# A change to a kernel

A Trainium2 kernel in raw Bass. Each change is traced through the code before it is run; then its result is given, and at the end why.

## The inputs

From the reference program:

~~~python
D_MODEL = 1024
BATCH = 1
SEQ = 256
DEPTH = 2
HEAD_DIM = 64
RWKV_DIM = 3 * D_MODEL // 8
CONV_DIM = D_MODEL // 4
ATTN_DIM = D_MODEL - RWKV_DIM - CONV_DIM
RWKV_HEADS = RWKV_DIM // HEAD_DIM
CONV_GROUPS = CONV_DIM // HEAD_DIM
ATTN_HEADS = ATTN_DIM // HEAD_DIM
DECAY_LORA = 32
ICLR_LORA = 32
VRES_LORA = 16
GATE_LORA = 64
RWKV_IN = 3 * RWKV_DIM + DECAY_LORA + ICLR_LORA + GATE_LORA
CONV_IN = 3 * CONV_DIM
ATTN_IN = 3 * ATTN_DIM
N_IN = RWKV_IN + CONV_IN + ATTN_IN
CONV_WIDTH = 3
DILATED_PATTERNS = ((128, 1), (512, 4), (2048, 16))
ATTN_BLOCK = 128
DIL_SPAN = ATTN_BLOCK * 16
ROPE_THETA = 10000.0
D_FF = 3584
N_EXPERTS = 8
TOP_K = 2
MOE_BLOCK = 128
N_DENSE = (DEPTH + 1) // 2
N_MOE = DEPTH // 2
NORM_EPS = 1e-6
GN_EPS = 64e-5
kernel_name = 'hybrid_rwkv7_shortconv_dilatedattn_moe'
~~~

The reference program's inputs, by name, type and shape:

~~~text
x: float32 [1, 256, 1024]
mix_norm: float32 [2, 1024]
w_in: float32 [2, 1024, 3200]
tshift_mu: float32 [2, 1280]
vres_w_in: float32 [1, 1024, 16]
vres_mu: float32 [1, 16]
vres_v0: float32 [1, 384]
vres_v2: float32 [1, 16, 384]
decay_w0: float32 [2, 384]
decay_w2: float32 [2, 32, 384]
iclr_a0: float32 [2, 384]
iclr_a2: float32 [2, 32, 384]
gate_g2: float32 [2, 64, 384]
k_k: float32 [2, 384]
k_a: float32 [2, 384]
r_k: float32 [2, 6, 64]
ln_x_w: float32 [2, 384]
ln_x_b: float32 [2, 384]
conv_w: float32 [2, 3, 256]
conv_out_norm: float32 [2, 4, 64]
q_norm: float32 [2, 64]
k_norm: float32 [2, 64]
attn_out_norm: float32 [2, 6, 64]
w_o: float32 [2, 1024, 1024]
ffn_norm: float32 [2, 1024]
dense_wg: float32 [1, 1024, 3584]
dense_wu: float32 [1, 1024, 3584]
dense_wd: float32 [1, 3584, 1024]
router: float32 [1, 1024, 8]
moe_wg: float32 [1, 8, 1024, 3584]
moe_wu: float32 [1, 8, 1024, 3584]
moe_wd: float32 [1, 8, 3584, 1024]
~~~

## The kernel

This version passes the check below. Parts that the changes do not touch are left out, as marked.

~~~python
from contextlib import ExitStack
import numpy as np
import concourse.bass as bass
from concourse import mybir
F32 = mybir.dt.float32
F32R = mybir.dt.float32r
I32 = mybir.dt.int32
U32 = mybir.dt.uint32
U8 = mybir.dt.uint8
ALU = mybir.AluOpType
ACT = mybir.ActivationFunctionType
AX = mybir.AxisListType
P = 128
D = 1024
T = 256
L = 2
KT = D // P
RW = 384
NRT = RW // P
HEADS = 6
HD = 64
# ... lines 22 to 24 left out
NE = 8
C = 64
NC = T // C
# ... lines 28 to 33 left out
PIECES = 4
# ... lines 35 to 47 left out
PARAM_COLS = {}
# ... lines 49 to 52 left out
    PARAM_COLS[_name] = (_at, _n)
    _at += _n
N_PARAM = _at
# ... lines 56 to 58 left out
        at, n = CONST_COLS[name]
# ... lines 60 to 76 left out
    bias = np.where(seen > 0, np.log(np.maximum(seen, 1)), -1e30)
# ... lines 78 to 91 left out
    for lev in range(6):
# ... lines 93 to 97 left out
def decoder_trunk(nc, x, consts, masks, params, lora, vres_v2, w_in, w_o, dense_wg, dense_wu, dense_wd,
                  router, gains, moe_wg, moe_wu, moe_wd, h_rows, out):
    with ExitStack() as ctx:
        def sem(name):
            return ctx.enter_context(nc.semaphore(name))
        ring = ctx.enter_context(nc.sbuf_tensor("ring", [P, SLOTS, HALF], F32))
        ARENA = 26220
        arena = ctx.enter_context(nc.sbuf_tensor("arena", [P, ARENA], F32))
        mask8 = ctx.enter_context(nc.sbuf_tensor("mask8", [P, 12 * C], U8))
        EXTRA = 3072
        spare = ctx.enter_context(nc.sbuf_tensor("spare", [P, EXTRA], F32))
# ... lines 109 to 116 left out
        acts_hi = ctx.enter_context(nc.sbuf_tensor("acts_hi", [P, KT * T], F32R))
        acts_lo = ctx.enter_context(nc.sbuf_tensor("acts_lo", [P, KT * T], F32R))
        da_hi = ctx.enter_context(nc.sbuf_tensor("da_hi", [P, 4 * T], F32R))
        da_lo = ctx.enter_context(nc.sbuf_tensor("da_lo", [P, 4 * T], F32R))
        pair_parts = ctx.enter_context(nc.sbuf_tensor("pair_parts", [P, 8 * NE], F32R))
        psum = ctx.enter_context(nc.psum_tensor("bank", [P, 8, 512], F32))
        bank = [psum[:, b, :] for b in range(8)]
        h_hi, h_lo = (a[:, :].rearrange("p (k t) -> p k t", k=KT) for a in (acts_hi, acts_lo))
# ... lines 125 to 134 left out
        keep = Region(arena[:, :], ARENA)
        cst = keep.take(N_CONST)
        prm = keep.take(L * N_PARAM)
# ... lines 138 to 142 left out
        small = keep.take(320)
        rms, eps, gn_eps = small[:, 300:302], small[:, 302:303], small[:, 303:304]
        conv_rms = small[:, 304:312]
        x_sums, root_of = small[:, 312:314], small[:, 314:315]
        top_gap = small[:, 160:162]
        phase = keep.at
        pT = keep.take(22 * T).rearrange("p (k t) -> p k t", k=22)
        v_att = keep.take(2 * RW).rearrange("p (b n) -> p b n", b=2)
        v_first = keep.take(NRT * T).rearrange("p (i t) -> p i t", i=NRT)
        w65 = keep.take(NRT * NC * (C + 1)).rearrange("p (i c t) -> p i c t", i=NRT, c=NC)
# ... lines 153 to 157 left out
        inv_w, a_gate, tmp1, tmp2 = [g.rearrange("p (i t) -> p i t", i=NRT) for g in gram]
        g_gate = keep.take(NRT * T).rearrange("p (i t) -> p i t", i=NRT)
        bonus = keep.take(NRT * T).rearrange("p (i t) -> p i t", i=NRT)
# ... lines 161 to 163 left out
        state = arena[:, keep.at - 2 * T:keep.at - 2 * T + NRT * HD].rearrange("p (i v) -> p i v", i=NRT)
# ... lines 165 to 180 left out
        extra = Region(spare[:, :], EXTRA)
        tok_a = extra.take(2 * RW)
        tok_v = extra.take(2 * RW)
# ... lines 184 to 189 stand in the diff
        u_tok, y_cross, y_tok = lv, lt, p1
        moe = Region(arena[:, phase:ARENA], ARENA - phase)
# ... lines 192 to 194 left out
        token_gate = pair_parts[:, :].rearrange("p (b e n) -> p b e n", b=2, e=NE)
# ... lines 196 to 215 left out
        def const(name, rows=P):
            at, n = CONST_COLS[name]
            return cst[0:rows, at:at + n]
        def param(l, name, i=0):
            at = l * N_PARAM + PARAM_COLS[name][0] + i
            return prm[:, at:at + 1]
        def spread(ap, n):
            return ap.rearrange("p (a m) -> p a m", a=1).to_broadcast([ap.shape[0], n, ap.shape[1]])
        def stretch(ap, n):
            return ap.rearrange("p (m a) -> p m a", a=1).to_broadcast([ap.shape[0], ap.shape[1], n])
# ... lines 226 to 264 left out
        pc_free = sem("pc_free")
# ... lines 266 to 276 left out
        conv_kept = sem("conv_kept")
        conv_root = sem("conv_root")
        conv_ready = sem("conv_ready")
        conv_spread = sem("conv_spread")
        conv_out = sem("conv_out")
        conv_high = sem("conv_high")
# ... lines 283 to 288 left out
        unit_done = sem("unit_done")
        pv_kept = sem("pv_kept")
        unit_kept = sem("unit_kept")
# ... lines 292 to 294 left out
        lora_done = sem("lora_done")
# ... lines 296 to 301 stand in the diff
        hs_root = sem("hs_root")
# ... lines 303 to 305 left out
        bonus_in = sem("bonus_in")
        bonus_sum = sem("bonus_sum")
        bonus_ready = sem("bonus_ready")
        rw_ready = sem("rw_ready")
# ... lines 310 to 337 left out
        st_ready = sem("st_ready")
# ... lines 339 to 352 left out
        o_ready = sem("o_ready")
        on_root = sem("on_root")
# ... lines 355 to 362 left out
        da_ready = sem("da_ready")
# ... lines 364 to 405 left out
        pool_step = sem("pool_step")
# ... lines 407 to 413 stand in the diff
            for place, ch in enumerate(CHUNKS):
                mine = [("cm", n) for n in range(4 * ch, 4 * ch + 4) if n < 22]
                if ch == 5:
                    mine += [("va", 0), ("va", 1)]
                if ch == 6:
# ... lines 419 to 430 stand in the diff
        WO_ORDER = (3, 4, 5, 6, 7, 0, 1, 2)
        DENSE0 = 4 * len(SPLIT_IN) + KT
# ... lines 433 to 435 left out
        def bank_place(l, u):
# ... lines 437 to 445 left out
        def kept(l, kind, n):
            return UNIT0[l] + [u[1:3] for u in units(l)].index((kind, n)) + 1
# ... lines 448 to 466 left out
        slot_of, count_of, before = [], [], []
# ... lines 468 to 561 left out
        def _(pool):
            pool_steps = [0]
            def then(ins):
                pool_steps[0] += 1
                ins.then_inc(pool_step, 1)
                pool.wait_ge(pool_step, pool_steps[0])
# ... lines 568 to 584 left out
            def add_swapped(l):
                pool.wait_ge(rope_ready, l + 1)
                for r0 in range(0, P, HD):
                    for a, b in ((r0, r0 + HD // 2), (r0 + HD // 2, r0)):
                        pool.dma_start(pT[a:a + HD // 2, 16:22, :], sq_qk[b:b + HD // 2, :, :],
# ... lines 590 to 598 stand in the diff
                pool.wait_ge(k_kept, 2 * l + 2)
                for n, mask in ((1, "strict"), (3, "incl")):
                    pool.tensor_tensor(by_six(gram[n]), by_six(gram[n]), spread(const(mask), 2 * HEADS),
# ... lines 602 to 646 left out
        def _(pe):
            def mm(out_, lhsT, rhs, start=True, stop=True):
                return pe.matmul(out_, lhsT, rhs, start=start, stop=stop)
# ... lines 650 to 697 left out
            def head_sum(n, tiles, b):
                for t in by_group(n, len(tiles)):
                    r0 = SEL_STEP * group_of(n, t)
                    first = t == min(v for v in range(len(tiles)) if group_of(n, v) == group_of(n, t))
# ... lines 702 to 708 stand in the diff
                pe.wait_ge(hs_root, n + 1)
                for t in by_group(n, n_tiles):
                    g = group_of(n, t)
                    at = (t // 2 if n % 2 else t % 2) * T
                    rows = slice(SEL_STEP * g, SEL_STEP * g + SEL_ROWS)
                    ins = mm(bank[banks[g]][:, at:at + T], selout[rows, t, :], head_rn[rows, :])
                    if last_of_group(n, t, n_tiles):
                        ins.then_inc(hs_bc, 1)
            def project(l, place, kind, n, first, final, u):
                ch = CHUNKS[place]
# ... lines 719 to 726 left out
                if kind == "vres":
# ... lines 728 to 730 left out
                    last.then_inc(unit_done, 1)
                    return
                for k in range(KT):
                    w = half_cols(slot_of[ns[k // 4]])[:, k % 4, :]
                    if first and ch in SPLIT_IN and k % 2 == 0:
                        pe.wait_ge(lo_ready, IN0[l, ch] + k // 2 + 1)
                    if ch in SPLIT_IN:
# ... lines 738 to 743 stand in the diff
                    else:
                        wide = P + VRES if l else P
                        last = mm(b[:, 0:wide], hT[:, k, n * P:(n + 1) * P], w[:, 0:wide], k == 0, k == KT - 1)
                last.then_inc(unit_done, 1)
            def project_together(l, ch, mine, us0, hooks):
                for q in range(PIECES):
                    pe.wait_ge(lo_ready, IN0[l, ch] + q + 1)
# ... lines 751 to 754 left out
                    for i in range(2):
# ... lines 756 to 769 left out
                        for m, (kind, n) in enumerate(mine):
                            b, at, _ = bank_place(l, us0 + m)
                            o = bank[b][:, at:at + T]
                            first, final = k == 0 and m % 2 == 0, k == KT - 1
# ... lines 774 to 810 left out
            def recurrence(l):
                kT, vT = pT[:, 3:6, :], pT[:, 6:9, :]
# ... lines 813 to 837 left out
                    return last
# ... lines 839 to 845 stand in the diff
                last.then_inc(gram_done, 1)
                for h, c in pairs_of((0, 1)):
# ... lines 848 to 853 stand in the diff
                pe.wait_ge(unit_kept, UNIT0[l] + N_UNITS[l])
# ... lines 855 to 974 left out
                pe.wait_ge(st_ready, 3 * l + 2)
# ... lines 976 to 989 stand in the diff
                out_tile(l, 0, range(KT)).then_inc(pc_free, 1)
                turn_output(l)
                out_tile(l, 1, range(KT)).then_inc(pc_free, 1)
                out_tile(l, 2, range(KT)).then_inc(pc_free, 1)
# ... lines 994 to 1001 left out
                out_tile(l, 3, range(KT)).then_inc(pc_free, 1)
# ... lines 1003 to 1014 stand in the diff
                qT, kT = pT[:, 16:19, :], pT[:, 19:22, :]
                a = HEADS * l + h
# ... lines 1017 to 1039 left out
            def times_v(l, h):
                a = HEADS * l + h
                pe.wait_ge(tp_kept, a + 1)
                cols = slice(h * HD, (h + 1) * HD)
                mm(bank[3][:, 384:448], probs_t[:, 0:P], v_att[:, 0, cols])
                mm(bank[3][:, 448:512], probs_t[:, P:2 * P], v_att[:, 0, cols], True, False)
                mm(bank[3][:, 448:512], probs_t[:, 2 * P:3 * P], v_att[:, 1, cols], False, True).then_inc(pv_done, 1)
# ... lines 1047 to 1070 left out
            for l in range(L):
# ... lines 1072 to 1075 left out
                def lora_wa():
# ... lines 1077 to 1080 left out
                def lora_g():
                    pe.wait_ge(lora_kept, LORA0[l] + 1)
                    lora_products(l, (("g", (4, 5)),))
                def lora_v():
                    if l:
# ... lines 1086 to 1092 stand in the diff
                    if ch in TOGETHER:
                        if unit[3]:
# ... lines 1095 to 1100 left out
                        head_sum(2 * l, [sq_qk[:, i, :] for i in range(6)], 4)
                    if at == ("cm", 7):
# ... lines 1103 to 1117 stand in the diff
                    for m in (2 * j, 2 * j + 1):
                        out_tile(l, 6, (m,))
# ... lines 1120 to 1122 left out
                    else:
                        last.then_inc(pc_free, 2)
# ... lines 1125 to 1317 left out
        def _(act):
            steps = [0]
            def then(ins):
                steps[0] += 1
                ins.then_inc(act_step, 1)
                act.wait_ge(act_step, steps[0])
            def copy(o, i, **kw):
                return act.activation(o, i, ACT.Copy, **kw)
# ... lines 1326 to 1329 left out
            def split_in(l, ch, pieces=range(4)):
                for q in pieces:
                    n = halves[("in", l, ch, q // 2)]
                    if q % 2 == 0:
                        act.wait_ge(ring_in[slot_of[n]], count_of[n])
                    act.wait_ge(pc_free, IN0[l, ch] + q + 1)
                    copy(w_hi[:, q, :], ring[:, slot_of[n], q % 2 * PIECE:(q % 2 + 1) * PIECE]).then_inc(hi_ready, 1)
            def split_out(l, i):
                k = WO_ORDER[i]
                n = halves[("o", l, k // 2, 0)]
                act.wait_ge(ring_in[slot_of[n]], count_of[n])
                act.wait_ge(pc_free, WO0[l] + i + 1)
                copy(w_hi[:, i % 4, :], ring[:, slot_of[n], k % 2 * PIECE:(k % 2 + 1) * PIECE]).then_inc(hi_ready, 1)
# ... lines 1343 to 1364 left out
            def first_norm():
# ... lines 1366 to 1384 left out
                split_in(0, 4, range(3, 4))
            def root(n):
# ... lines 1387 to 1398 stand in the diff
                    if l:
                        copy(pv_tok[:, n, :], b[:, P:P + VRES]).then_inc(pv_kept, 1)
                    ins = copy(v_att[:, n, 2 * P:3 * P], b[:, 0:P])
                ins.then_inc(unit_kept, 1)
            def keep_pair(l, ch, kind, n):
                act.wait_ge(pc_free, PIECES + IN0[l, ch] + PIECES)
                b = bank[bank_place(l, [v[1:3] for v in units(l)].index((kind, n)))[0]][:, :]
                b = b.rearrange("p (n t) -> p n t", n=2)
                copy(pT[:, n:n + 2, :] if kind == "cm" else v_att[:, 0:2, 0:2 * P], b).then_inc(unit_kept, 2)
            def keep_lora(l, n, o, banks, func, bias):
                act.wait_ge(lora_done, LORA0[l] + (2, 2, 3, 4)[n])
                for i in range(NRT):
                    src = bank[banks[i // 2]][:, i % 2 * T:i % 2 * T + T]
                    if bias:
                        last = act.activation(o[:, i, :], src, func, bias=param(l, bias, i))
                    else:
                        last = copy(o[:, i, :], src)
                last.then_inc(lora_kept, 1)
            def recurrence(l):
# ... lines 1418 to 1435 left out
                for lev in range(1, 6):
# ... lines 1437 to 1449 left out
                    if lev == 5:
                        for u in range(2):
# ... lines 1452 to 1457 stand in the diff
                    copy(lv[:, u * RW:(u + 1) * RW], bank[u][:, 0:RW]).then_inc(lv_kept, 1)
# ... lines 1459 to 1461 left out
                copy(u_tok[0:C, 0:RW], bank[4][0:C, 0:RW])
                copy(p1[C:P, 0:RW], bank[4][C:P, 0:RW]).then_inc(p1_kept, 1)
# ... lines 1464 to 1469 stand in the diff
                    copy(y_cross[q:q + C, u * RW:(u + 1) * RW].rearrange("p (i e d) -> p e i d", i=NRT, e=2),
                         psum[q:q + C, 0:2, 0:NRT * HD].rearrange("p e (i d) -> p e i d", i=NRT)).then_inc(
                             yc_kept, 1)
                keep_cross(1)
# ... lines 1474 to 1493 stand in the diff
                                   scale=param(l, "out_g", i)).then_inc(att_out, 1)
                act.wait_ge(gn_var, l + 1)
                act.activation(small[:, 64:76], small[:, 64:76], ACT.Sqrt, bias=gn_eps, scale=1.0 / HD).then_inc(gn_root, 1)
# ... lines 1497 to 1528 left out
            def split(kind, j, at1, pieces=range(4)):
                for q in pieces:
                    c = 4 * place_of[(kind, j)] + q
                    h = c // 2
                    if q % 2 == 0:
                        act.wait_ge(ring_in[e_slot[h]], at1 * (16 * FILLS) + e_count[h])
                    act.wait_ge(pc_free, at1 * PIECES_E + (MOE0 + c + 1))
                    raw = ring[:, e_slot[h], c % 2 * PIECE:(c % 2 + 1) * PIECE]
                    copy(w_hi[:, q, :], raw).then_inc(hi_ready, 1)
            for l in range(L):
# ... lines 1539 to 1554 left out
                act.activation(sq_qk, pT[:, 16:22, :], ACT.Square).then_inc(qk_sq, 1)
# ... lines 1556 to 1559 left out
                if l:
# ... lines 1561 to 1567 stand in the diff
                act.activation(lora_in[64:128, :], lora_in[64:128, :], ACT.Sigmoid).then_inc(lora_act, 1)
                split_in(l, 0, range(3, 4))
                split_in(l, 1, range(0, 1))
                act.wait_ge(params_in, 16)
# ... lines 1572 to 1594 stand in the diff
                    split("g", 0, 0, range(0, 2))
# ... lines 1596 to 1599 left out
                    act.activation(rms, rms, ACT.Sqrt, bias=eps, scale=1.0 / D).then_inc(rt_ready, 1)
# ... lines 1601 to 1638 left out
                def gathered(at1):
                    for f in range(2):
                        act.wait_ge(ga_done, at1 * 2 + (f + 1))
                        copy(xg_hi[:, f * CW:(f + 1) * CW], bank[1 + 2 * f][:, :]).then_inc(ga_kept, 1)
# ... lines 1643 to 1694 left out
        def _(dve):
            steps = [0]
            def then(ins):
                steps[0] += 1
                ins.then_inc(dve_step, 1)
                dve.wait_ge(dve_step, steps[0])
# ... lines 1701 to 1703 left out
            def split_in(l, ch, pieces=range(4)):
                for q in pieces:
                    n = halves[("in", l, ch, q // 2)]
                    dve.wait_ge(hi_ready, IN0[l, ch] + q + 1)
                    TT(w_lo[:, q, :], ring[:, slot_of[n], q % 2 * PIECE:(q % 2 + 1) * PIECE],
                       w_hi[:, q, :].bitcast(F32), ALU.subtract).then_inc(lo_ready, 1)
            def split_out(l, i):
                k = WO_ORDER[i]
                n = halves[("o", l, k // 2, 0)]
                dve.wait_ge(hi_ready, WO0[l] + i + 1)
                TT(w_lo[:, i % 4, :], ring[:, slot_of[n], k % 2 * PIECE:(k % 2 + 1) * PIECE],
                   w_hi[:, i % 4, :].bitcast(F32), ALU.subtract).then_inc(lo_ready, 1)
# ... lines 1716 to 1755 left out
            def shift(l, p_, mu, t_, o_=None, rows=P):
                n = p_.shape[1]
                t_ = t_[:, 0:n, :]
                then(TS(t_[0:rows, :, 0:1], p_[0:rows, :, 0:1], -1.0, None, ALU.mult))
                then(TT(t_[0:rows, :, 1:T], p_[0:rows, :, 0:T - 1], p_[0:rows, :, 1:T], ALU.subtract))
                for i in range(n):
# ... lines 1762 to 1767 stand in the diff
                then(TS(head_rn[rows, :], bank[b][rows, 0:T], first, second, *ops))
                dve.reciprocal(head_rn[rows, :], head_rn[rows, :]).then_inc(hs_rec, 1)
            def recurrence(l):
# ... lines 1771 to 1787 left out
                for lev in range(1, 6):
# ... lines 1789 to 1791 left out
                    for e in range(2):
# ... lines 1793 to 1795 left out
                            copied(half(inv, e), lmask[:, 0, lev, :], 6 + e).then_inc(inv_ready, 1)
# ... lines 1797 to 1804 stand in the diff
                for q in range(2):
                    TS(ta_t.rearrange("p i (u q t) -> p u i q t", u=2, q=2)[:, :, :, q, :],
                       bank[q][:, 0:QUAD].rearrange("p (u i t) -> p u i t", u=2, i=NRT), 1.0, None,
                       ALU.mult).then_inc(ta_kept, 1)
                def state_update(c):
                    ci = 3 * l + c
                    dve.wait_ge(st_done, ci + 1)
# ... lines 1812 to 1821 stand in the diff
                        return ap[q:q + C, u * RW:(u + 1) * RW].rearrange("p (i e d) -> p e i d", i=NRT, e=2)
                    dve.wait_ge(u_done, 3 * l + c)
                    dve.wait_ge(p1_kept, 2 * l + u + 1)
                    TT(by_parity(u_tok), psum[q:q + C, 6:8, 0:NRT * HD].rearrange("p e (i d) -> p e i d", i=NRT),
                       by_parity(p1), ALU.add).then_inc(u_ready, 1)
# ... lines 1827 to 1851 stand in the diff
                dve.wait_ge(y_done, l + 1)
# ... lines 1853 to 1915 left out
            out_ss = small[:, 96:108]
# ... lines 1917 to 1923 left out
            def split(kind, j, at1, pieces=range(4)):
                for q in pieces:
                    c = 4 * place_of[(kind, j)] + q
                    dve.wait_ge(hi_ready, at1 * PIECES_E + (MOE0 + c + 1))
                    raw = ring[:, e_slot[c // 2], c % 2 * PIECE:(c % 2 + 1) * PIECE]
                    TT(w_lo[:, q, :], raw, w_hi[:, q, :].bitcast(F32), ALU.subtract).then_inc(lo_ready, 1)
            dve.memset(spare[:, 0:T], 0.0).then_inc(warm_set, 1)
            dve.memset(gn_eps, GN_EPS)
            dve.memset(eps, NORM_EPS).then_inc(eps_set, 1)
            dve.wait_ge(params_in, 16)
            for l in range(L):
                if l:
# ... lines 1936 to 1941 stand in the diff
                    TT(router_w, router_w, stretch(prm[:, gain0:gain0 + KT], NE), ALU.mult).then_inc(router_set, 1)
                split_in(l, 5)
# ... lines 1944 to 1960 left out
                if l:
                    dve.wait_ge(unit_kept, kept(l, "vres", 0))
                    pv3 = pv.rearrange("p (a t) -> p a t", a=1)
                    shift(l, pv3, lambda i: param(l, "vres_mu"), tmp1, None, 16).then_inc(vres_shifted, 1)
# ... lines 1965 to 1967 left out
                TT(sq_qk, qk, spread(const("sin"), 6), ALU.mult)
                TT(qk, qk, spread(const("cos"), 6), ALU.mult).then_inc(rope_ready, 1)
# ... lines 1970 to 1976 stand in the diff
                    for c in range(NC):
# ... lines 1978 to 2022 stand in the diff
                for i in range(NRT):
                    STT(aT[:, i, :].rearrange("p (c t) -> p c t", c=NC),
                        kk[:, i, :].rearrange("p (c t) -> p c t", c=NC), -1.0, w65[:, i, :, 0:C],
# ... lines 2026 to 2031 stand in the diff
                    if j < 3:
                        dve.wait_ge(wo_done, 3 * l + j + 1)
                    else:
                        dve.wait_ge(pc_free, PIECES + WO0[l] + KT)
                    two = xT[:, 2 * j:2 * j + 2, :]
                    TT(two, two, bank[WO_BANKS[j]][:, :].rearrange("p (k t) -> p k t", k=2), ALU.add).then_inc(
# ... lines 2038 to 2076 left out
            def per(ap):
                return ap.rearrange("p (b e) -> p b e", b=2)
# ... lines 2079 to 2115 left out
            def finish_ranks():
# ... lines 2117 to 2124 left out
                TS(flag[:, :], cmax, float(P), None, ALU.is_gt).then_inc(flag_ready, 1)
                dve.wait_ge(flag_ready, 1)
            def work_out_gates():
                dve.wait_ge(route_exp, 1)
                then(TS(g1, e2, 1.0, None, ALU.add))
                then(dve.reciprocal(g1, g1))
                then(TT(g2, e2, g1, ALU.mult))
# ... lines 2132 to 2152 stand in the diff
                            ga_low, 1)
                def multiply(j, at1):
                    dve.wait_ge(sl_done, at1 * NJ + (j + 1))
                    dve.wait_ge(pc_free, at1 * PIECES_E + (MOE0 + 4 * (place_of[("u", j)] + 1) + PIECES))
# ... lines 2157 to 2187 left out
                if p:
                    then(TS(rank, rank, -float(P), None, ALU.add))
# ... lines 2190 to 2202 stand in the diff
                for hf in range(2):
                    TS(slot_half[:, hf:hf + 1], pairs[:, NE - 1, 0:1], 2.0, float(hf), ALU.mult, ALU.add)
# ... lines 2205 to 2254 left out
~~~

## The check

Each version is built for the chip and then run in the instruction-level simulator with its race detector on. The run must end, and the outputs must be finite and agree with the reference within bounds. A version can fail by a data race, a semaphore race, a deadlock, NaN or inf, wrong values, a read of memory that it has not written, or a refusal by the build. The simulator fills memory that was never written with NaN and refuses most reads of bytes that still belong to an earlier tile. The race detector takes semaphore waits and drains, with what follows from them, as order. Queue order serves between TensorE's matmuls and transposes, except in the row-tile case below; on another engine it does not order a compute instruction's write after an earlier compute instruction's read, whatever the distance. It also counts as data races, when nothing orders them, two engines on one PSUM bank and 32-partition quadrant, reads included; two matmuls from different row tiles of one tiling mode into one bank and quadrant; and two Pool instructions in which different Q7 cores both read or both write the same 16 partitions, the cores being counted from each operand's start partition. A wait on an engine's compute instruction covers its earlier compute instructions. Most reads of SBUF or PSUM bytes last written under another tensor's name are refused, padding included.

## Change 1, to the kernel above

~~~diff
--- before.py
+++ after.py
@@ -184,6 +184,11 @@
         ta_t = extra.take(NRT * T).rearrange("p (i t) -> p i t", i=NRT)
         probs_t = extra.take(3 * P)
         state_tmp = extra.take(NRT * HD).rearrange("p (i v) -> p i v", i=NRT)
+        mu_part = spare[:, 0:3 * NRT * T].rearrange("p (k t) -> p k t", k=3 * NRT)
+        v_sig = arena[:, keep.at - 6 * P:keep.at].rearrange("p (i t) -> p i t", i=NRT)
+        mu_rest = [small[:, 240 + 9 * l:249 + 9 * l] for l in range(L)]
+        ka_rest = [small[:, 260 + 3 * l:263 + 3 * l] for l in range(L)]
+        v0_less = small[:, 268:271]
         conv_tmp = over.take(T)
         tok_b = tok_all[:, 0:2 * RW]
         tok_k = hT.rearrange("p k t -> p (k t)")[:, 0:2 * RW]
@@ -296,6 +301,8 @@
         lora_kept = sem("lora_kept")
         cs_ready = sem("cs_ready")
         w_ready = sem("w_ready")
+        rest_set = sem("rest_set")
+        v_saved = sem("v_saved")
         hs_sq = sem("hs_sq")
         hs_sum = sem("hs_sum")
         hs_rec = sem("hs_rec")
@@ -407,7 +414,7 @@
         CHUNKS = (4, 5, 6, 2, 0, 1, 3)
         N_UNITS = (26, 27)
         UNIT0 = (0, 26)
-        LORAS = (3, 4)
+        LORAS = (3, 5)
         LORA0 = (0, 3)
         def units(l):
             got = []
@@ -419,12 +426,11 @@
                     mine = [("vb", 0), ("vb", 1)] + ([("vres", 0)] if l else [])
                 got += [(place, *m, i == 0, i == len(mine) - 1) for i, m in enumerate(mine)]
             return got
-        SPLIT_IN = (4, 5, 2, 0, 1)
-        TOGETHER = (4, 5, 2, 0)
+        SPLIT_IN = (4, 5, 2, 0, 1, 3)
+        TOGETHER = (4, 5, 2, 0, 3)
         UNIT_BANKS = {4: (0, 0, 1, 1), 5: (2, 2, 3, 3), 6: (0, 1, 0), 2: (2, 2, 3, 3), 0: (0, 0, 1, 1), 1: (2, 3, 0, 1),
-                      3: (2, 3, 1, 0)}
-        SINGLE = (10, 11)
-        SINGLE0 = (0, 10)
+                      3: (3, 3, 0, 0)}
+        SINGLE0 = (0, 6)
         IN0 = {(l, ch): l * 4 * (len(SPLIT_IN) + 2 + 3 * NJ) + 4 * i
                for l in range(L) for i, ch in enumerate(SPLIT_IN)}
         WO0 = [l * 4 * (len(SPLIT_IN) + 2 + 3 * NJ) + 4 * len(SPLIT_IN) for l in range(L)]
@@ -590,9 +596,12 @@
                                        accum_op=ALU.add).then_inc(swapped_in, 16)
             for l in range(L):
                 add_swapped(l)
-                pool.wait_ge(unit_done, SINGLE0[l] + SINGLE[l])
+                pool.wait_ge(pc_free, PIECES + IN0[l, 3] + PIECES)
                 pool.tensor_copy(by_six(inv), spread(eye, 2 * HEADS)).then_inc(inv_init, 1)
                 pool.tensor_copy(by_six(invT), spread(eye, 2 * HEADS)).then_inc(inv_init, 1)
+                if l == 0:
+                    pool.wait_ge(rw_ready, 1)
+                    pool.dma_start(v_first, pT[:, 6:9, :]).then_inc(v_saved, 16)
                 pool.wait_ge(b_kept, 2 * l + 2)
                 pool.tensor_tensor(by_six(gram[2]), by_six(gram[2]), spread(const("incl"), 2 * HEADS),
                                    ALU.mult).then_inc(raw_masked, 1)
@@ -702,7 +711,7 @@
                     final = last_of_group(n, t, len(tiles))
                     ins = mm(bank[b][r0:r0 + SEL_STEP, 0:T], selin[:, t, :], tiles[t], first, final)
                     if t == 0 and n % 2:
-                        ins.then_inc(pc_free, PIECES)
+                        ins.then_inc(pc_free, 1)
                     if final:
                         ins.then_inc(hs_sum, 1)
             def head_spread(n, n_tiles, banks):
@@ -738,6 +747,8 @@
                         ws = slice(k % 2 * CW + n % 4 * P, k % 2 * CW + (n % 4 + 1) * P)
                         last = three(b[:, 0:T], w_hi[:, k // 2, ws], w_lo[:, k // 2, ws], h_hi[:, k, :], h_lo[:, k, :],
                                      k == 0, k == KT - 1)
+                        if final and k in (1, 3, 5):
+                            last.then_inc(pc_free, 1)
                     elif kind == "cm":
                         c0 = n % 4 * P
                         last = mm(b[:, 0:T], w[:, c0:c0 + P], hT[:, k, :], k == 0, k == KT - 1)
@@ -839,7 +850,7 @@
                 pe.wait_ge(hs_used, 2 * l + 2)
                 pe.wait_ge(rw_ready, l + 1)
                 pe.wait_ge(bonus_ready, l + 1)
-                pe.wait_ge(unit_kept, kept(l, "cm", 14))
+                pe.wait_ge(unit_kept, kept(l, "cm", 7))
                 for (h, c), (h2, c2) in zip(pairs_of((0,)), pairs_of((1,))):
                     with_a_and_r(bT, 4, h, c)
                     last = narrow(bT, aT, 1, h2, c2)
@@ -848,6 +859,7 @@
                     last = narrow(aT, bT, 6 + h % 2, h, c)
                 last.then_inc(gram_done, 1)
                 pe.wait_ge(sc_read, HEADS * l + 1)
+                pe.wait_ge(unit_kept, kept(l, "cm", 13))
                 for h, c in pairs_of((0,)):
                     last = with_a_and_r(kT, 2, h, c)
                 last.then_inc(gram_done, 1)
@@ -976,14 +988,14 @@
                 pe.wait_ge(yc_kept, 3 * l + 1)
                 from_state(2)
                 state_terms(2, tok_k, tok_v, True, False)
-                times_v(l, 5)
                 pe.wait_ge(u_ready, 3 * l + 2)
                 state_terms(2, tok_b, u_tok, False, True).then_inc(st_done, 1)
+                times_v(l, 5)
                 pe.wait_ge(st_ready, 3 * l + 3)
                 pe.wait_ge(yc_kept, 3 * l + 2)
                 from_state(3)
+                spread_conv(l)
                 outputs((2, 3), gram[3], tok_v, True)
-                spread_conv(l)
                 pe.wait_ge(u_ready, 3 * l + 3)
                 outputs((2, 3), gram[2], u_tok, False).then_inc(y_done, 1)
                 pe.wait_ge(yc_kept, 3 * l + 3)
@@ -1003,12 +1015,11 @@
                 out_tile(l, 4, range(KT)).then_inc(pc_free, 1)
             def spread_conv(l):
                 pe.wait_ge(conv_ready, l + 1)
-                pe.wait_ge(o_ready, HEADS * l + HEADS)
                 for t in range(2):
                     for b in range(2):
                         for e in range(2):
                             at = b * 4 + t * 2 + e
-                            last = mm(bank[3][e * HD:(e + 1) * HD, t * T + b * P:t * T + (b + 1) * P],
+                            last = mm(bank[4][e * HD:(e + 1) * HD, t * T + b * P:t * T + (b + 1) * P],
                                       conv_rms[:, at:at + 1].to_broadcast([P, HD]), ident)
                 last.then_inc(conv_spread, 1)
             def scores(l, h):
@@ -1086,7 +1097,16 @@
                         pe.wait_ge(lora_kept, LORA0[l] + 2)
                         pe.wait_ge(vres_shifted, l)
                         lora_products(l, (("v", (6, 7)),))
-                HOOKS = {2: {1: lambda: head_spread(2 * l, 6, (5, 6, 7))}, 0: {1: lora_wa, 2: lora_g, 3: lora_v}}
+                def sum_bonus():
+                    pe.wait_ge(bonus_in, l + 1)
+                    for i in range(NRT):
+                        last = mm(bank[(4, 7)[i // 2]][:, i % 2 * T:i % 2 * T + T], const("pair"), tmp2[:, i, :])
+                    last.then_inc(bonus_sum, 1)
+                def first_scores():
+                    pe.wait_ge(unit_kept, kept(l, "cm", 4))
+                    scores(l, 0)
+                HOOKS = {2: {1: lambda: head_spread(2 * l, 6, (5, 6, 7))}, 0: {1: lora_wa, 2: lora_g, 3: lora_v},
+                         3: {1: lambda: head_spread(2 * l + 1, 3, (5, 6)), 2: sum_bonus, 3: first_scores}}
                 for u, unit in enumerate(us):
                     ch = CHUNKS[unit[0]]
                     at = unit[1:3]
@@ -1103,15 +1123,6 @@
                         pe.wait_ge(lora_kept, LORA0[l] + LORAS[l])
                         pe.wait_ge(hs_sq, l + 1)
                         head_sum(2 * l + 1, [tmp1[:, i, :] for i in range(NRT)], 4)
-                    if at == ("cm", 13):
-                        head_spread(2 * l + 1, 3, (5, 6))
-                    if at == ("cm", 14):
-                        pe.wait_ge(bonus_in, l + 1)
-                        for i in range(NRT):
-                            last = mm(bank[(4, 7)[i // 2]][:, i % 2 * T:i % 2 * T + T], const("pair"), tmp2[:, i, :])
-                        last.then_inc(bonus_sum, 1)
-                        pe.wait_ge(unit_kept, kept(l, "cm", 12))
-                        scores(l, 0)
                 recurrence(l)
                 out_tile(l, 5, range(KT)).then_inc(pc_free, 1)
                 for j in range(4):
@@ -1387,12 +1398,24 @@
                 act.wait_ge(hs_rec, n + 1)
                 rows = slice(0, SEL_STEP * SEL_GROUPS[n % 2])
                 act.activation(head_rn[rows, :], head_rn[rows, :], ACT.Sqrt).then_inc(hs_root, 1)
+            def keep_shifted(l, n, src):
+                act.activation(mu_part[:, n, :], src, ACT.Identity, scale=param(l, "mu", n))
+                return act.activation(pT[:, n, :], src, ACT.Identity, scale=mu_rest[l][:, n:n + 1])
+            def keep_pair_shifted(l, ch, n):
+                act.wait_ge(pc_free, PIECES + IN0[l, ch] + PIECES)
+                b = bank[bank_place(l, [v[1:3] for v in units(l)].index(("cm", n)))[0]]
+                for i in range(2):
+                    o = b[:, i * T:(i + 1) * T]
+                    if n + i < 3 * NRT:
+                        keep_shifted(l, n + i, o).then_inc(unit_kept, 1)
+                    else:
+                        copy(pT[:, n + i, :], o).then_inc(unit_kept, 1)
             def keep_unit(l, kind, n):
                 u = [v[1:3] for v in units(l)].index((kind, n))
                 act.wait_ge(unit_done, SINGLE0[l] + [v[1:3] for v in singles(l)].index((kind, n)) + 1)
                 b = bank[bank_place(l, u)[0]]
                 if kind == "cm":
-                    ins = copy(pT[:, n, :], b[:, 0:T])
+                    ins = keep_shifted(l, n, b[:, 0:T])
                 elif kind == "vres":
                     ins = copy(pv[0:16, :], b[0:16, 0:T])
                 else:
@@ -1452,6 +1475,8 @@
                             keep_tok(4 + u, tok_a[:, u * RW:(u + 1) * RW], 6 + u)
                     if lev >= 3:
                         output_squares(l, lev - 3)
+                    if lev == 1:
+                        split_out(l, 3)
                 keep_probs(l, 4)
                 for u in range(2):
                     act.wait_ge(lv_done, 2 * l + u + 1)
@@ -1464,6 +1489,8 @@
                 act.wait_ge(p1_done, 2 * l + 2)
                 copy(p1[:, RW:2 * RW], bank[5][:, 0:RW]).then_inc(p1_kept, 1)
                 exponentials(l, 5)
+                act.wait_ge(conv_kept, l + 1)
+                act.activation(conv_rms, conv_rms, ACT.Sqrt).then_inc(conv_root, 1)
                 def keep_cross(c):
                     act.wait_ge(yc_done, 3 * l + c)
                     q, u = c % 2 * C, c // 2
@@ -1474,20 +1501,18 @@
                 keep_probs(l, 5)
                 output_squares(l, 3)
                 output_squares(l, 4)
-                act.wait_ge(conv_kept, l + 1)
-                act.activation(conv_rms, conv_rms, ACT.Sqrt).then_inc(conv_root, 1)
                 keep_cross(2)
                 output_squares(l, 5)
+                keep_cross(3)
+                for i in range(2):
+                    act.wait_ge(conv_out, 2 * l + i + 1)
+                    copy(h_hi[:, 3 + i, :], pT[:, 10 + i, :]).then_inc(conv_high, 1)
                 act.wait_ge(o_squared, HEADS * (l + 1))
                 act.activation(small[:, 96:108], small[:, 96:108], ACT.Sqrt, bias=eps, scale=1.0 / HD).then_inc(on_root, 1)
-                keep_cross(3)
                 act.wait_ge(bonus_ready, l + 1)
                 for i in range(NRT):
                     last = act.activation(bonus[:, i, :], bonus[:, i, :], ACT.Identity, bias=param(l, "ln_b", i))
                 last.then_inc(bonus_biased, 1)
-                for i in range(2):
-                    act.wait_ge(conv_out, 2 * l + i + 1)
-                    copy(h_hi[:, 3 + i, :], pT[:, 10 + i, :]).then_inc(conv_high, 1)
                 act.wait_ge(ot_done, l + 1)
                 for i in range(NRT):
                     act.activation(h_hi[:, 5 + i, :], bank[(4, 3)[i // 2]][:, i % 2 * T:i % 2 * T + T], ACT.Identity,
@@ -1561,7 +1586,8 @@
                     keep_unit(l, "vres", 0)
                 root(2 * l)
                 split_in(l, 0, range(0, 3))
-                keep_pair(l, 2, "cm", 8)
+                act.wait_ge(rest_set, 1)
+                keep_pair_shifted(l, 2, 8)
                 keep_pair(l, 2, "cm", 10)
                 act.wait_ge(lora_ready, l + 1)
                 act.activation(lora_in[0:32, :], lora_in[0:32, :], ACT.Tanh)
@@ -1572,23 +1598,30 @@
                 keep_lora(l, 0, sig_w, (4, 5), ACT.Sigmoid, "w0")
                 keep_lora(l, 1, a_gate, (6, 7), ACT.Sigmoid, "a0")
                 split_in(l, 1, range(1, 4))
-                keep_pair(l, 0, "cm", 0)
-                keep_pair(l, 0, "cm", 2)
+                keep_pair_shifted(l, 0, 0)
+                keep_pair_shifted(l, 0, 2)
                 keep_lora(l, 2, g_gate, (4, 5), ACT.Copy, None)
                 if l:
-                    keep_lora(l, 3, bonus, (6, 7), ACT.Sigmoid, "vres_v0")
-                for kind, n in [("cm", n) for n in (4, 5, 6, 7, 12, 13, 14, 15)]:
+                    keep_lora(l, 3, v_sig, (6, 7), ACT.Sigmoid, "vres_v0")
+                    for i in range(NRT):
+                        last = act.activation(bonus[:, i, :], bank[(6, 7)[i // 2]][:, i % 2 * T:i % 2 * T + T],
+                                              ACT.Sigmoid, bias=v0_less[:, i:i + 1], scale=-1.0)
+                    last.then_inc(lora_kept, 1)
+                for kind, n in [("cm", n) for n in (4, 5, 6, 7)]:
                     keep_unit(l, kind, n)
                     if (kind, n) == ("cm", 5):
                         act.wait_ge(cs_ready, l + 1)
                         then(act.activation(inv_w.rearrange("p i (c t) -> p i c t", c=NC), w65[:, :, :, 1:C + 1],
                                             ACT.Exp, scale=DECAY))
                         act.activation(w65, w65, ACT.Exp, scale=-DECAY).then_inc(w_ready, 1)
-                    if (kind, n) == ("cm", 12):
-                        root(2 * l + 1)
-                        act.activation(root_of, eps, ACT.Exp)
-                    if n in (7, 12, 13, 14):
-                        split_out(l, (7, 12, 13, 14).index(n))
+                    if n >= 6:
+                        split_in(l, 3, range(2 * (n - 6), 2 * (n - 5)))
+                root(2 * l + 1)
+                act.activation(root_of, eps, ACT.Exp)
+                for i in range(3):
+                    split_out(l, i)
+                for n in (12, 14):
+                    keep_pair(l, 3, "cm", n)
                 recurrence(l)
                 if l:
                     act.dma_start(gain_rows, gains).then_inc(gain_in, 16)
@@ -1762,6 +1795,9 @@
                     o = p_[0:rows, i, :] if o_ is None else o_
                     ins = STT(o, t_[0:rows, i, :], mu(i)[0:rows, :], p_[0:rows, i, :], ALU.mult, ALU.add)
                 return ins
+            def add_shifted(l, at):
+                own = pT[:, at:at + NRT, 1:T]
+                then(TT(own, own, mu_part[:, at:at + NRT, 0:T - 1], ALU.add))
             def head_factor(n, b, first, second, ops):
                 dve.wait_ge(hs_sum, sum(SEL_GROUPS) * (n // 2) + SEL_GROUPS[0] + n % 2 * SEL_GROUPS[1])
                 rows = slice(0, SEL_STEP * SEL_GROUPS[n % 2])
@@ -1797,8 +1833,8 @@
                         dve.wait_ge(tt_done, 10 * l + 2 * (lev - 1) + e + 1)
                         dve.wait_ge(invt_ready, 12 * l + 2 * (lev - 1) + e + 1)
                         copied(half(invT, e), lmask[:, 1, lev, :], 4 + e).then_inc(invt_ready, 1)
-                    if lev <= 2:
-                        split_out(l, lev + 1)
+                    if lev < 5:
+                        split_out(l, lev - 1)
                 largest_score(l, 5)
                 keep_output(l, 4)
                 dve.wait_ge(ta_done, l + 1)
@@ -1812,10 +1848,15 @@
                     end = w65[:, :, c, C:C + 1].to_broadcast([P, NRT, HD])
                     terms = bank[4][:, 0:NRT * HD].rearrange("p (i v) -> p i v", i=NRT)
                     if c:
-                        then(TT(state_tmp, terms, state, ALU.add))
-                        TT(state, state_tmp, end, ALU.mult).then_inc(st_ready, 1)
+                        for i in range(NRT):
+                            last = STT(state[:, i, :], terms[:, i, :], w65[:, i, c, C:C + 1], state_tmp[:, i, :],
+                                       ALU.mult, ALU.add)
+                        last.then_inc(st_ready, 1)
                     else:
                         TT(state, terms, end, ALU.mult).then_inc(st_ready, 1)
+                def decay_state(c):
+                    dve.wait_ge(st_ready, 3 * l + c)
+                    then(TT(state_tmp, state, w65[:, :, c, C:C + 1].to_broadcast([P, NRT, HD]), ALU.mult))
                 def add_u(c):
                     q, u = c % 2 * C, c // 2
                     def by_parity(ap):
@@ -1827,25 +1868,27 @@
                 def scale_conv(i):
                     dve.wait_ge(conv_spread, l + 1)
                     return STT(pT[:, 10 + i, :], pT[:, 12 + i, :], param(l, "conv_g", i),
-                               bank[3][:, i * T:(i + 1) * T], ALU.mult, ALU.mult)
+                               bank[4][:, i * T:(i + 1) * T], ALU.mult, ALU.mult)
                 state_update(0)
+                decay_state(1)
                 add_u(1)
+                dve.wait_ge(conv_root, l + 1)
+                dve.reciprocal(conv_rms, conv_rms).then_inc(conv_ready, 1)
                 state_update(1)
-                dve.wait_ge(st_ready, 3 * l + 2)
+                decay_state(2)
                 add_u(2)
                 state_update(2)
+                dve.wait_ge(st_ready, 3 * l + 3)
                 keep_output(l, 5)
-                dve.wait_ge(conv_root, l + 1)
-                dve.reciprocal(conv_rms, conv_rms).then_inc(conv_ready, 1)
                 add_u(3)
                 scale_conv(0).then_inc(conv_out, 1)
                 scale_conv(1).then_inc(conv_out, 1)
-                dve.wait_ge(on_root, l + 1)
-                then(dve.reciprocal(out_ss, out_ss))
                 for i in range(2):
                     dve.wait_ge(conv_high, 2 * l + i + 1)
                     TT(h_lo[:, 3 + i, :], pT[:, 10 + i, :], h_hi[:, 3 + i, :].bitcast(F32),
                        ALU.subtract).then_inc(y_low, 1)
+                dve.wait_ge(on_root, l + 1)
+                then(dve.reciprocal(out_ss, out_ss))
                 TT(o12, o12, stretch(out_ss, HD), ALU.mult).then_inc(on_ready, 1)
                 y3 = y_tok.rearrange("p (a d) -> p a d", d=HD)
                 mean, var = small[:, 108:120], small[:, 64:76]
@@ -1936,6 +1979,12 @@
                     norm(2, l, "mix_norm", lambda pieces: split_in(1, 4, pieces))
                 else:
                     first_norm()
+                    for i in range(L):
+                        mu0, ka0 = (i * N_PARAM + PARAM_COLS[name][0] for name in ("mu", "k_a"))
+                        TS(mu_rest[i], prm[:, mu0:mu0 + 3 * NRT], -1.0, 1.0, ALU.mult, ALU.add)
+                        TS(ka_rest[i], prm[:, ka0:ka0 + NRT], -1.0, 1.0, ALU.mult, ALU.add)
+                    v00 = N_PARAM + PARAM_COLS["vres_v0"][0]
+                    TS(v0_less, prm[:, v00:v00 + NRT], -1.0, None, ALU.mult).then_inc(rest_set, 1)
                 rT, kT, vT = pT[:, 0:3, :], pT[:, 3:6, :], pT[:, 6:9, :]
                 if l:
                     gain0 = N_PARAM * l + PARAM_COLS["ffn_norm"][0]
@@ -1970,7 +2019,7 @@
                 split_in(l, 0, range(3, 4))
                 split_in(l, 1)
                 dve.wait_ge(unit_kept, kept(l, "cm", 2))
-                then(shift(l, rT, lambda i: param(l, "mu", i), tmp1))
+                add_shifted(l, 0)
                 dve.memset(w65[:, :, :, 0:1], 0.0)
                 dve.wait_ge(lora_kept, LORA0[l] + 1)
                 for i in range(NRT):
@@ -1978,45 +2027,45 @@
                         last = dve.tensor_tensor_scan(w65[:, i, c, 1:C + 1], const("ones")[:, 0:C],
                                                       sig_w[:, i, c * C:(c + 1) * C], 0.0, ALU.mult, ALU.add)
                 last.then_inc(cs_ready, 1)
+                dve.wait_ge(lora_kept, LORA0[l] + 2)
+                for i in range(NRT):
+                    last = TS(tmp2[:, i, :], a_gate[:, i, :], param(l, "k_a", i), ka_rest[l][:, i:i + 1], ALU.mult, ALU.add)
+                then(last)
+                if l:
+                    dve.wait_ge(lora_kept, LORA0[l] + 4)
+                    dve.wait_ge(v_saved, 16)
+                    then(TT(v_first, v_first, v_sig, ALU.mult))
                 dve.wait_ge(unit_kept, kept(l, "cm", 5))
-                then(shift(l, kT, lambda i: param(l, "mu", 3 + i), tmp1))
+                add_shifted(l, 3)
                 for i in range(NRT):
                     last = TS(kk[:, i, :], kT[:, i, :], param(l, "k_k", i), None, ALU.mult)
                 then(last)
                 TT(tmp1, kk, kk, ALU.mult).then_inc(hs_sq, 1)
-                dve.wait_ge(lora_kept, LORA0[l] + 2)
-                for i in range(NRT):
-                    last = TS(tmp2[:, i, :], a_gate[:, i, :], 1.0, param(l, "k_a", i), ALU.subtract, ALU.mult)
-                then(last)
-                for i in range(NRT):
-                    last = STT(kT[:, i, :], tmp2[:, i, :], 1.0, kT[:, i, :], ALU.add, ALU.mult)
-                then(last)
+                then(TT(kT, kT, tmp2, ALU.mult))
+                split_in(l, 3, range(0, 2))
                 for i in range(NRT):
                     last = STT(tmp2[:, i, :], rT[:, i, :], param(l, "r_k", i), kT[:, i, :], ALU.mult, ALU.mult)
                 last.then_inc(bonus_in, 1)
                 dve.wait_ge(bonus_in, l + 1)
                 dve.wait_ge(w_ready, l + 1)
+                head_factor(2 * l + 1, 4, 1e-24, None, (ALU.max,))
+                split_in(l, 3, range(2, 3))
                 TT(kT, kT, inv_w, ALU.mult)
                 TT(r_scaled.rearrange("p i (c t) -> p i c t", c=NC), rT.rearrange("p i (c t) -> p i c t", c=NC),
                    w65[:, :, :, 1:C + 1], ALU.mult)
-                head_factor(2 * l + 1, 4, 1e-24, None, (ALU.max,))
+                split_in(l, 3, range(3, 4))
                 dve.wait_ge(unit_kept, kept(l, "cm", 7))
-                then(shift(l, vT, lambda i: param(l, "mu", 6 + i), tmp1))
-                if l == 0:
-                    then(TS(v_first, vT, 1.0, None, ALU.mult))
-                else:
-                    dve.wait_ge(lora_kept, LORA0[l] + 4)
-                    then(TT(tmp1, v_first, vT, ALU.subtract))
-                    then(TT(tmp1, tmp1, bonus, ALU.mult))
-                    then(TT(vT, vT, tmp1, ALU.add))
+                add_shifted(l, 6)
+                if l:
+                    dve.wait_ge(lora_kept, LORA0[l] + 5)
+                    then(TT(vT, vT, bonus, ALU.mult))
+                    then(TT(vT, vT, v_first, ALU.add))
                 dve.wait_ge(hs_bc, sum(SEL_GROUPS) * (l + 1))
                 for g, i in ((0, 0), (1, 1), (0, 2)):
                     last = TT(kk[:, i, :], kk[:, i, :], bank[5 + g][:, i // 2 * T:i // 2 * T + T], ALU.mult)
                 last.then_inc(hs_used, 1)
                 dve.wait_ge(hs_used, 2 * l + 2)
                 then(TT(a_gate, kk, a_gate, ALU.mult))
-                split_out(l, 0)
-                split_out(l, 1)
                 dve.wait_ge(bonus_sum, l + 1)
                 TT(bonus[:, 0:2, :], bank[4][:, :].rearrange("p (i t) -> p i t", i=2), vT[:, 0:2, :], ALU.mult)
                 TT(bonus[:, 2, :], bank[7][:, 0:T], vT[:, 2, :], ALU.mult).then_inc(bonus_ready, 1)
@@ -2026,6 +2075,8 @@
                         ALU.mult, ALU.mult)
                 TT(bT, a_gate, inv_w, ALU.mult).then_inc(rw_ready, 1)
                 recurrence(l)
+                if l == 0:
+                    dve.wait_ge(v_saved, 16)
                 first_pieces = (lambda pieces: split("g", 0, 0, pieces)) if l else (
                     lambda pieces: dense_split("g", 0, pieces))
                 for j in range(4):
@@ -2132,21 +2183,19 @@
                 then(TT(per(gates), per(first), stretch(g1, NE), ALU.mult))
                 then(TT(per(cand), per(second), stretch(g2, NE), ALU.mult))
                 then(TT(gates, gates, cand, ALU.add))
+                for n in (0, 3):
+                    TS(token_gate[:, :, :, n], stretch(const("token"), NE), 1.0, None, ALU.mult)
+                then(TS(token_gate[:, :, :, 1], per(gates), 1.0, None, ALU.mult))
+                then(TT(token_gate[:, :, :, 2], per(gates), token_gate[:, :, :, 1].bitcast(F32), ALU.subtract))
             def moe_pass(p):
                 def place_tokens():
                     for b in range(2):
                         TT(onehot[b], spread(const("iota"), NE), stretch(per(rank)[:, b, :], P),
                            ALU.is_equal).then_inc(oh_ready, 1)
                     dve.wait_ge(oh_ready, 2 * p + 2)
-                    if p == 0:
-                        work_out_gates()
-                        for n in (0, 3):
-                            TS(token_gate[:, :, :, n], stretch(const("token"), NE), 1.0, None, ALU.mult)
-                        then(TS(token_gate[:, :, :, 1], per(gates), 1.0, None, ALU.mult))
-                        then(TT(token_gate[:, :, :, 2], per(gates), token_gate[:, :, :, 1].bitcast(F32), ALU.subtract))
                     dve.memset(gate_e, 0.0).then_inc(pairs_ready, 1)
-                def gathered(at1):
-                    for f in range(2):
+                def gathered(at1, halves_=range(2)):
+                    for f in halves_:
                         dve.wait_ge(ga_kept, at1 * 2 + (f + 1))
                         fs = slice(f * CW, (f + 1) * CW)
                         TT(xg_lo[:, fs], bank[1 + 2 * f][:, :], xg_hi[:, fs].bitcast(F32), ALU.subtract).then_inc(
@@ -2190,13 +2239,15 @@
                     place_tokens()
                     gathered(first)
                     split("g", 0, first)
+                    split("u", 0, first)
                 else:
-                    gathered(first)
+                    gathered(first, range(0, 1))
+                    work_out_gates()
+                    gathered(first, range(1, 2))
                     split("g", 0, 0, range(3, 4))
                     finish_ranks()
-                    split("u", 0, 0, range(0, 2))
+                    split("u", 0, 0)
                     place_tokens()
-                split("u", 0, first, range(0 if p else 2, 4))
                 split("g", 1, first)
                 dve.wait_ge(pairs_done, p + 1)
                 pairs = bank[7][:, 0:4 * NE].rearrange("p (e n) -> p e n", e=NE)
~~~

### Trace

1. Hunks in diff order.
 - Buffers: `mu_part` over `spare[:, 0:2304]`; `v_sig` over the last 768 words of `keep`; `mu_rest`, `ka_rest`, `v0_less` in `small` 240–270.
 - Semaphores `rest_set`, `v_saved`. `LORAS` becomes (3,5).
 - Chunk 3 joins `SPLIT_IN` and `TOGETHER`, banks (3,3,0,0); `SINGLE0` becomes (0,6).
 - Pool: the `inv` wait moves to `pc_free`; a DMA writes `v_first`.
 - PE: `pc_free` increments for chunk 1; unit waits cm14 to cm7 plus cm13; `times_v(l, 5)` and `spread_conv` move, the latter to bank 4; three hooks for chunk 3.
 - ACT: `keep_shifted`, a second sigmoid, `split_in(l, 3)`, moved `split_out`, conv root and conv copies.
 - DVE: `add_shifted`, k and v algebra, `decay_state`, conv reorder, gates moved.

2. Shift algebra. The old form is p[t] + mu(p[t-1]-p[t]), with p[0](1-mu) at t=0. ACT now writes mu·p to `mu_part` and (1-mu)·p to `pT`; `add_shifted` adds `mu_part[..., 0:T-1]` to `pT[..., 1:T]`. Column 0 keeps (1-mu)p. Equal.

3. Are the scales ready? `act.wait_ge(params_in, 16)` comes after the first `keep_pair_shifted`. But `act.wait_ge(rest_set, 1)` precedes it. DVE passed `dve.wait_ge(params_in, 16)` before its TS chain, and the single increment sits on the last TS, so both `prm` and the three new tables are covered. The indices end at 258, 266 and 271 of 320; hidden uses of `small` are not visible.

4. `mu_part` aliasing. `tok_a` 0:768, `tok_v` 768:1536, `ta_t` 1536:2304: exactly the 2304 words, so `probs_t` and `state_tmp` stay clear. Does ACT overwrite `tok_a` before DVE has read `mu_part`? The token copies follow PE work behind `pe.wait_ge(rw_ready, l + 1)`, and DVE's `add_shifted` calls precede that increment. In layer 1 ACT's writes follow PE `pc_free` counts, hence PE's layer-0 reads. The initial `spare[:, 0:T]` memset is signalled by `warm_set`, though its consumer is not printed.

5. Unit counts. Layer 0: 4+4+2+4+4+4+4 = 26. `keep_pair_shifted` increments once per tile, two per pair, in unit order (8,9,10,11, 0..3, 4..7, 12..15). `kept(l, "cm", 2)` therefore covers r. cm8 precedes cm7, so v is covered by `kept(l, "cm", 7)`. Singles: vb0, vb1 and cm4–7 give 6, matching `SINGLE0`.

6. `pc_free` for chunk 1. Formerly 4 on `head_sum`. Now the final unit, cm7, gives 1 at k = 1, 3, 5 and `head_sum` gives 1: again 4. Units 4–6 have finished all pieces, and within cm7 piece 0 is last read at k = 1. The freeing points are right.

7. Deadlock around chunk 3? ACT splits pieces 0,1 after keeping cm6, needing cm7's k=1,3. Pieces 2,3 follow cm7; piece 3 needs `head_sum`, which waits `hs_sq` and `lora_kept` (3 or 5 in the layer). DVE raises `hs_sq` before any `split_in(l, 3)`. Then DVE does pieces 0,1, then `bonus_in`, `head_factor` (needs `hs_sum`), then pieces 2 and 3. ACT `root(2 * l + 1)` follows its piece 3. Hook 1 needs `hs_root`, hook 2 `bonus_in`, hook 3 `kept cm4`; none needs a later PE instruction. No cycle.

8. Bank 4 in `sum_bonus`: does PE overwrite what `head_factor` is reading? `bonus_in` comes before that read, so it does not protect it. Hook 1 does: `pe.wait_ge(hs_root, n + 1)` follows ACT's root, which follows `hs_rec`, which follows DVE's read. Banks 5–7 were read by ACT before `LORAS[l]` was reached, including the second sigmoid, which increments after its last activation.

9. Recurrence banks. cm4 was last in bank 2, cm7 in bank 1; bank 3 now holds cm12/13 and bank 0 cm14/15. New waits: cm4 before `scores`, cm7 first, cm13 before the kT products; the `UNIT0+N_UNITS` wait afterwards is unchanged. This agrees with the old mapping. The wait for cm5 and cm6 before chunk 3 is in left-out lines.

10. Value mix. `bonus` = sigmoid(-x-v0) = 1-s; `v_first` becomes v_first·s, so v(1-s)+v_first·s is the old result. k: a·ka+(1-ka) = 1+(a-1)ka. The in-place chain is separated by `then`; `kT *= inv_w` follows the `bonus_in` wait that covers the STT reading kT.

11. `v_first` save. Pool waits `rw_ready` 1, then copies final v. DVE waits `v_saved` 16 after layer 0's recurrence, before later reuse, and again before the layer-1 product. `b_kept` follows `rw_ready`, so Pool is not blocked wrongly. What `v_sig` overlays is in left-out lines; ACT writes it before `cs_ready` is waited, so safety there rests on what those 768 words hold.

12. State. `state_tmp` = state·end, then terms·end+`state_tmp`: the same sum. `decay_state(1)` and `(2)` wait `st_ready` 3l+1 and 3l+2, which orders both the state read and reuse of `state_tmp`. The scalar `w65[:, i, c, C:C+1]` is [P,1], and the STT has one PSUM tensor input, within what the Trainium skill's PSUM page permits VectorE.

13. `spread_conv` in bank 4. State terms were last read by `state_update(2)`; PE waits `st_ready` 3l+3 before `from_state(3)` and the spread. Next printed reader of bank 4 is ACT after `ot_done`; the transposes need normalised `o12`, whose `on_ready` DVE raises after `scale_conv`. `conv_ready` comes from DVE after `add_u(1)`; ACT's root precedes `keep_cross(1)`. Does PE wait for `keep_cross(1)` before feeding `conv_kept`? The producer is not printed, but no feeder stands from the `st_ready` 3l+2 wait onwards. `add_u(3)` precedes `scale_conv`, so `y_done` is reached. `keep_cross(2)` precedes `output_squares(5)`, so head 5 is not needed early.

14. Out-projection splits: ACT pieces 0–2 and 3 at lev 1; DVE 0..3 at lev 1..4. Each once, in order.

15. MoE: `token_gate` is written before `place_tokens` and covered by `pairs_ready`. `work_out_gates` now waits `route_exp` before the second `ga_low` and rewrites `cand` before `finish_ranks`. The ACT position of `route_exp` and that function's reads are left out; nothing printed conflicts.

16. Forecast. No printed line yields a fault. The riskiest visible access is `sum_bonus` into bank 4, closed by hook 1's `hs_root` wait. Residual risk lies in the hidden overlays of `v_sig` and whatever shares bytes with `h_hi`/`h_lo`, now live through chunk 3; a failure there would be a data race first. A pass is expected.

Verdict before the run: it passes the check (chance of passing: 70 in 100).

### Result

The version passed the check.

## Why change 1 passed

A near version failed with a data race:

~~~text
RaceCondition: Single-core race (core 0)
WRITE(arena) without proper synchronization with prior op READ(arena) that updates v_saved to 16, but this WRITE only waited on v_saved >= 0. The prior op is SDMA packets on SWDGE queue 0 (qPoolDynamic) engines 0,1,2,3,4,5,6,7,8,9,10,11,12,13,14,15 (#4 on engine 0).
Prior Instruction I-984 :  PL DMACopy wait:S[rw_ready]>=1 out=[dt.float32@arena_set+14850:[[26220, 128], [1, 768]]] in=[dt.float32@arena_set+9986:[[26220, 128], [1, 768]]] queue=qPoolDynamic mode=Copy oob_is_err=True cce_op=AluOpType.bypass single_packet=False ant_dge_precooked=False  update:S[v_saved]+=16
[cut]
~~~

From that version to this one:

~~~diff
--- before.py
+++ after.py
@@ -2076,4 +2076,6 @@
                 TT(bT, a_gate, inv_w, ALU.mult).then_inc(rw_ready, 1)
                 recurrence(l)
+                if l == 0:
+                    dve.wait_ge(v_saved, 16)
                 first_pieces = (lambda pieces: split("g", 0, 0, pieces)) if l else (
                     lambda pieces: dense_split("g", 0, pieces))
~~~

The place where the near version broke is the new Pool copy `pool.dma_start(v_first, pT[:, 6:9, :]).then_inc(v_saved, 16)`. It reads `pT` 6 to 8 after `rw_ready`, and, without a wait on `v_saved` ahead of the next write of those bytes, nothing printed forces it to finish first. The line that keeps it right is `if l == 0: dve.wait_ge(v_saved, 16)` after `recurrence(l)`.

The near version lacks only that line. Its message names the copy I-984, whose source 9986 and destination 14850 differ by 4864 words: 22·256 + 768 − 6·256, exactly `pT[:, 6:9, :]` to `v_first`. A later arena write had waited only for `v_saved >= 0`.

The message is cut before the writer. It is likely an early layer-1 `pT` write, such as ACT's `keep_shifted`, or a feed-forward write that reuses those bytes. The layer-1 `dve.wait_ge(v_saved, 16)` also stands in the near version, but it guards the `v_first` product and comes too late for that write. In the passing version the DVE wait precedes the residual adds, and later engines inherit the order through semaphores that are partly left out.

The rule is in the Trainium skill's DMA page, and the message agrees: only the full completion count of 16 shows that the transfer is over. The simulator pass settles nothing about the chip (not run).

The trace in hindsight. The forecast was right. Step 11 decided it: it puts the `v_saved` wait "after layer 0's recurrence, before later reuse", which is the line the near version lacks. It names neither the later writer nor the semaphores that carry the wait on to other engines. Step 16 then ranks a PSUM access as the riskiest, although the near run shows that the DMA's source read was the one place known to break. The recounts hold: 26 units, 6 singles, 2304 words of `mu_part`, four `pc_free` increments. The result settles, for this simulator run, the doubts of steps 11 and 16 about overlays. Steps 4, 9, 11, 13 and 15 rested partly on left-out lines.

To carry over. When a compute copy becomes a DMA, look for the next write of its source as well as the first read of its destination, and check that a wait for the full completion count of 16 comes before each.
